# Query rows and decay rows loaded as one partition by DMA and spread to 128 partitions by a GpSimd partition broadcast

A Trainium2 kernel in raw Bass, reviewed for correctness before it was run.

## The reference

~~~python
import jax, jax.numpy as jnp
from jax import lax
import numpy as np
D_MODEL = 1024
BATCH = 1
SEQ = 256
DEPTH = 1
DEC_BATCH = 8
DEC_SEQ = 1
PAST_LEN = 1024
PAGE_SIZE = 128
ATT_HEADS = 8
ATT_HD = D_MODEL // ATT_HEADS
ATT_W = ATT_HEADS * ATT_HD
ROT_DIM = ATT_HD // 4
ROPE_THETA = 500000.0
MOBA_BLOCK = 256
MOBA_TOPK = 3
Q_BLOCK = 64
ML_HEADS = 4
ML_HD = D_MODEL // ML_HEADS
ML_W = ML_HEADS * ML_HD
ML_CHUNK = 64
EPS = 1e-6
SPLIT_SIZES = (ATT_W, ATT_W, ATT_W, ATT_W, ML_W, ML_W, ML_W, ML_W, ML_W, D_MODEL, D_MODEL, ML_HEADS, ML_HEADS)
PROJ_W = 4 * ATT_W + 5 * ML_W + 2 * D_MODEL + 2 * ML_HEADS
kernel_name = 'moba_mlstm_parallel_hybrid_step'
def rms_norm(x, w):
    xf = x.astype(jnp.float32)
    y = xf * lax.rsqrt(jnp.mean(xf * xf, axis=-1, keepdims=True) + EPS)
    return (y * w.astype(jnp.float32)).astype(x.dtype)
def partial_rope(x, pos):
    half = ROT_DIM // 2
    inv = ROPE_THETA ** (-(jnp.arange(half, dtype=jnp.float32) * 2.0) / ROT_DIM)
    ang = pos.astype(jnp.float32)[:, None] * inv[None, :]
    cos, sin = jnp.cos(ang)[:, None, :], jnp.sin(ang)[:, None, :]
    xf = x.astype(jnp.float32)
    x1, x2 = xf[..., :half], xf[..., half:ROT_DIM]
    out = jnp.concatenate([x1 * cos - x2 * sin, x2 * cos + x1 * sin, xf[..., ROT_DIM:]], axis=-1)
    return out.astype(x.dtype)
def branch_inputs(x, pos, norm_w, w_in, b_gates, q_norm_w, k_norm_w):
    B, S, _ = x.shape
    xn = rms_norm(x, norm_w)
    points, acc = [], 0
    for s in SPLIT_SIZES[:-1]:
        acc += s
        points.append(acc)
    aq, ak, av, az, mq, mk, mv, mo, mz, ga, gm, mi, mf = jnp.split(xn @ w_in, points, axis=-1)
    aq = partial_rope(rms_norm(aq.reshape(B, S, ATT_HEADS, ATT_HD), q_norm_w), pos)
    ak = partial_rope(rms_norm(ak.reshape(B, S, ATT_HEADS, ATT_HD), k_norm_w), pos)
    av = av.reshape(B, S, ATT_HEADS, ATT_HD)
    mq = mq.reshape(B, S, ML_HEADS, ML_HD).transpose(0, 2, 1, 3)
    mk = mk.reshape(B, S, ML_HEADS, ML_HD).transpose(0, 2, 1, 3) * (ML_HD ** -0.5)
    mv = mv.reshape(B, S, ML_HEADS, ML_HD).transpose(0, 2, 1, 3)
    gates = jnp.concatenate([mi, mf], axis=-1).astype(jnp.float32) + b_gates.astype(jnp.float32)
    ig = gates[..., :ML_HEADS].transpose(0, 2, 1)
    lf = jax.nn.log_sigmoid(gates[..., ML_HEADS:]).transpose(0, 2, 1)
    return aq, ak, av, az, mq, mk, mv, ig, lf, mo, mz, ga, gm
def moba_prompt(q, k, v):
    B, S, H, hd = q.shape
    nb = -(-S // MOBA_BLOCK)
    pad = ((0, 0), (0, nb * MOBA_BLOCK - S), (0, 0), (0, 0))
    k_blk = jnp.pad(k.astype(jnp.float32), pad).reshape(B, nb, MOBA_BLOCK, H, hd)
    v_blk = jnp.pad(v.astype(jnp.float32), pad).reshape(B, nb, MOBA_BLOCK, H, hd)
    qf = q.astype(jnp.float32)
    k_mean = jnp.mean(k_blk, axis=2)
    gate = jnp.einsum('bshd,bnhd->bhsn', qf, k_mean)
    q_block = jnp.arange(S) // MOBA_BLOCK
    gate = jnp.where(jnp.arange(nb)[None, :] < q_block[:, None], gate, -jnp.inf)
    top = min(MOBA_TOPK, nb)
    _, sel = lax.top_k(gate, top)
    valid = sel < q_block[None, None, :, None]
    k_bh = k_blk.transpose(0, 3, 1, 2, 4)
    v_bh = v_blk.transpose(0, 3, 1, 2, 4)
    nqb = S // Q_BLOCK
    def to_items(t):
        t = jnp.moveaxis(t.reshape(B, H, nqb, Q_BLOCK, *t.shape[3:]), 2, 1)
        return t.reshape(B * nqb, H, Q_BLOCK, *t.shape[4:])
    items = (to_items(qf.transpose(0, 2, 1, 3)), to_items(sel), to_items(valid),
             jnp.repeat(jnp.arange(B, dtype=jnp.int32), nqb), jnp.tile(jnp.arange(nqb, dtype=jnp.int32), B))
    h_ix = jnp.arange(H)[:, None, None]
    k_local = jnp.arange(MOBA_BLOCK)
    q_local = jnp.arange(Q_BLOCK)
    scale = hd ** -0.5
    n_sel = top * MOBA_BLOCK
    def attend(item):
        qi, si, vi, b, qb = item
        kb, vb = k_bh[b], v_bh[b]
        k_sel, v_sel = kb[h_ix, si], vb[h_ix, si]
        s_sel = jnp.einsum('hqd,hqjkd->hqjk', qi, k_sel) * scale
        s_sel = jnp.where(vi[..., None], s_sel, -jnp.inf).reshape(H, Q_BLOCK, n_sel)
        own = (qb * Q_BLOCK) // MOBA_BLOCK
        k_own, v_own = kb[:, own], vb[:, own]
        s_own = jnp.einsum('hqd,hkd->hqk', qi, k_own) * scale
        causal = own * MOBA_BLOCK + k_local[None, :] <= qb * Q_BLOCK + q_local[:, None]
        s_own = jnp.where(causal, s_own, -jnp.inf)
        p = jax.nn.softmax(jnp.concatenate([s_sel, s_own], axis=-1), axis=-1)
        p_sel = p[..., :n_sel].reshape(H, Q_BLOCK, top, MOBA_BLOCK)
        return jnp.einsum('hqjk,hqjkd->qhd', p_sel, v_sel) + jnp.einsum('hqk,hkd->qhd', p[..., n_sel:], v_own)
    out = lax.map(attend, items)
    return out.reshape(B, S, H, hd).astype(q.dtype)
def moba_sample(q, k_new, v_new, cache_k, cache_v, page_table):
    DB, DS, H, hd = q.shape
    n_pages = page_table.shape[1]
    ppb = MOBA_BLOCK // PAGE_SIZE
    n_full = (n_pages * PAGE_SIZE) // MOBA_BLOCK
    own_page0 = n_full * ppb
    scale = hd ** -0.5
    qf = q.astype(jnp.float32)
    parts = []
    if n_full > 0:
        k_full = cache_k[page_table[:, :own_page0]].astype(jnp.float32)
        k_mean = jnp.mean(k_full.reshape(DB, n_full, MOBA_BLOCK, H, hd), axis=2)
        gate = jnp.einsum('bqhd,bnhd->bhqn', qf, k_mean)
        top = min(MOBA_TOPK, n_full)
        _, sel = lax.top_k(gate, top)
        logical = sel[..., None] * ppb + jnp.arange(ppb)
        phys = page_table[jnp.arange(DB)[:, None, None, None, None], logical]
        h_ix = jnp.arange(H)[None, :, None, None, None]
        k_sel = cache_k[phys, :, h_ix, :].reshape(DB, H, DS, top * MOBA_BLOCK, hd)
        v_sel = cache_v[phys, :, h_ix, :].reshape(DB, H, DS, top * MOBA_BLOCK, hd)
        parts.append((jnp.einsum('bqhd,bhqkd->bhqk', qf, k_sel.astype(jnp.float32)) * scale, v_sel, True))
    if n_pages > own_page0:
        k_own = cache_k[page_table[:, own_page0:]].reshape(DB, -1, H, hd)
        v_own = cache_v[page_table[:, own_page0:]].reshape(DB, -1, H, hd)
        parts.append((jnp.einsum('bqhd,bkhd->bhqk', qf, k_own.astype(jnp.float32)) * scale, v_own, False))
    s_new = jnp.einsum('bqhd,bkhd->bhqk', qf, k_new.astype(jnp.float32)) * scale
    s_new = jnp.where(jnp.tril(jnp.ones((DS, DS), dtype=bool)), s_new, -jnp.inf)
    parts.append((s_new, v_new, False))
    p = jax.nn.softmax(jnp.concatenate([s for s, _, _ in parts], axis=-1), axis=-1)
    out = jnp.zeros((DB, DS, H, hd), jnp.float32)
    off = 0
    for s, vals, per_query in parts:
        w = s.shape[-1]
        pb = p[..., off:off + w]
        off += w
        if per_query:
            out = out + jnp.einsum('bhqk,bhqkd->bqhd', pb, vals.astype(jnp.float32))
        else:
            out = out + jnp.einsum('bhqk,bkhd->bqhd', pb, vals.astype(jnp.float32))
    return out.astype(q.dtype)
def mlstm_chunk(carry, chunk):
    c_prev, n_prev, m_prev = (t.astype(jnp.float32) for t in carry)
    q, k, v, ig, lf = (t.astype(jnp.float32) for t in chunk)
    L = q.shape[2]
    b = jnp.cumsum(lf, axis=-1)
    causal = jnp.tril(jnp.ones((L, L), dtype=bool))
    log_w = jnp.where(causal, b[..., :, None] - b[..., None, :] + ig[..., None, :], -jnp.inf)
    log_inter = b + m_prev[..., None]
    m_t = jnp.maximum(log_inter, jnp.max(log_w, axis=-1))
    w_intra = jnp.exp(log_w - m_t[..., None])
    w_inter = jnp.exp(log_inter - m_t)
    s = jnp.einsum('bhtd,bhsd->bhts', q, k) * w_intra
    num = w_inter[..., None] * jnp.einsum('bhtd,bhde->bhte', q, c_prev) + jnp.einsum('bhts,bhse->bhte', s, v)
    den = w_inter * jnp.einsum('bhtd,bhd->bht', q, n_prev) + jnp.sum(s, axis=-1)
    h = num / jnp.maximum(jnp.abs(den), jnp.exp(-m_t))[..., None]
    m_new = m_t[..., -1]
    a_prev = jnp.exp(b[..., -1] + m_prev - m_new)
    a_s = jnp.exp(b[..., -1:] - b + ig - m_new[..., None])
    c_new = a_prev[..., None, None] * c_prev + jnp.einsum('bhs,bhsd,bhse->bhde', a_s, k, v)
    n_new = a_prev[..., None] * n_prev + jnp.einsum('bhs,bhsd->bhd', a_s, k)
    return (c_new, n_new, m_new), h
def mlstm_prompt(q, k, v, ig, lf):
    B, H, S, dk = q.shape
    dv = v.shape[-1]
    nc = S // ML_CHUNK
    def chunks(t):
        return jnp.moveaxis(t.reshape(B, H, nc, ML_CHUNK, *t.shape[3:]), 2, 0)
    init = (jnp.zeros((B, H, dk, dv), jnp.float32), jnp.zeros((B, H, dk), jnp.float32), jnp.zeros((B, H), jnp.float32))
    state, h = lax.scan(mlstm_chunk, init, (chunks(q), chunks(k), chunks(v), chunks(ig), chunks(lf)))
    h = jnp.moveaxis(h, 0, 2).reshape(B, H, S, dv).transpose(0, 2, 1, 3)
    return h, state
def merge_branches(x, attn, az, h, mo, mz, ga, gm, mh_norm_w, w_proj_attn, w_proj_mlstm, w_out):
    B, S, _ = x.shape
    h = h.astype(x.dtype).reshape(B, S, ML_W) * jax.nn.sigmoid(mo)
    h = rms_norm(h.reshape(B, S, ML_HEADS, ML_HD), mh_norm_w).reshape(B, S, ML_W)
    y_att = (attn.reshape(B, S, ATT_W) * jax.nn.silu(az)) @ w_proj_attn
    y_ml = (h * jax.nn.silu(mz)) @ w_proj_mlstm
    return x + (jax.nn.sigmoid(ga) * y_att + jax.nn.sigmoid(gm) * y_ml) @ w_out
def setup_inputs(seed: int = 0) -> dict:
    key = jax.random.key(seed)
    ks = jax.random.split(key, 20)
    n_pages = PAST_LEN // PAGE_SIZE
    n_used = DEC_BATCH * n_pages
    n_pool = (n_used * 5) // 4
    nrm = jax.random.normal
    page_table = jax.random.permutation(ks[0], n_pool)[:n_used].reshape(DEC_BATCH, n_pages).astype(jnp.int32)
    b_gates = jnp.concatenate([0.1 * nrm(ks[1], (DEPTH, ML_HEADS)), 3.0 + 0.5 * nrm(ks[2], (DEPTH, ML_HEADS))], axis=-1)
    return {
        'x_prompt': nrm(ks[3], (BATCH, SEQ, D_MODEL), jnp.float32),
        'x_sample': nrm(ks[4], (DEC_BATCH, DEC_SEQ, D_MODEL), jnp.float32),
        'cache_k': nrm(ks[5], (DEPTH, n_pool, PAGE_SIZE, ATT_HEADS, ATT_HD), jnp.float32),
        'cache_v': nrm(ks[6], (DEPTH, n_pool, PAGE_SIZE, ATT_HEADS, ATT_HD), jnp.float32),
        'page_table': page_table,
        'state_mlstm_C': 0.05 * nrm(ks[7], (DEPTH, DEC_BATCH, ML_HEADS, ML_HD, ML_HD), jnp.float32),
        'state_mlstm_n': 0.1 * nrm(ks[8], (DEPTH, DEC_BATCH, ML_HEADS, ML_HD), jnp.float32),
        'state_mlstm_m': 0.5 * nrm(ks[9], (DEPTH, DEC_BATCH, ML_HEADS), jnp.float32),
        'norm_w': 1.0 + 0.02 * nrm(ks[10], (DEPTH, D_MODEL), jnp.float32),
        'w_in': nrm(ks[11], (DEPTH, D_MODEL, PROJ_W), jnp.float32) * D_MODEL ** -0.5,
        'b_gates': b_gates,
        'q_norm_w': 1.0 + 0.02 * nrm(ks[12], (DEPTH, ATT_HD), jnp.float32),
        'k_norm_w': 1.0 + 0.02 * nrm(ks[13], (DEPTH, ATT_HD), jnp.float32),
        'mh_norm_w': 1.0 + 0.02 * nrm(ks[14], (DEPTH, ML_HD), jnp.float32),
        'w_proj_attn': nrm(ks[15], (DEPTH, ATT_W, D_MODEL), jnp.float32) * ATT_W ** -0.5,
        'w_proj_mlstm': nrm(ks[16], (DEPTH, ML_W, D_MODEL), jnp.float32) * ML_W ** -0.5,
        'w_out': nrm(ks[17], (DEPTH, D_MODEL, D_MODEL), jnp.float32) * D_MODEL ** -0.5,
    }
def reference(x_prompt, x_sample, cache_k, cache_v, page_table, state_mlstm_C, state_mlstm_n, state_mlstm_m,
              norm_w, w_in, b_gates, q_norm_w, k_norm_w, mh_norm_w, w_proj_attn, w_proj_mlstm, w_out):
    S = x_prompt.shape[1]
    DS = x_sample.shape[1]
    past = page_table.shape[1] * PAGE_SIZE
    pos_p = jnp.arange(S, dtype=jnp.int32)
    pos_s = past + jnp.arange(DS, dtype=jnp.int32)
    st_dtype = state_mlstm_C.dtype
    y_p, y_s = x_prompt, x_sample
    k_p, v_p, c_p, n_p, m_p = [], [], [], [], []
    k_s, v_s, c_s, n_s, m_s = [], [], [], [], []
    for l in range(DEPTH):
        aq, ak, av, az, mq, mk, mv, ig, lf, mo, mz, ga, gm = branch_inputs(
            y_p, pos_p, norm_w[l], w_in[l], b_gates[l], q_norm_w[l], k_norm_w[l])
        attn = moba_prompt(aq, ak, av)
        h, (c_new, n_new, m_new) = mlstm_prompt(mq, mk, mv, ig, lf)
        y_p = merge_branches(y_p, attn, az, h, mo, mz, ga, gm, mh_norm_w[l], w_proj_attn[l], w_proj_mlstm[l], w_out[l])
        k_p.append(ak); v_p.append(av); c_p.append(c_new); n_p.append(n_new); m_p.append(m_new)
        aq, ak, av, az, mq, mk, mv, ig, lf, mo, mz, ga, gm = branch_inputs(
            y_s, pos_s, norm_w[l], w_in[l], b_gates[l], q_norm_w[l], k_norm_w[l])
        attn = moba_sample(aq, ak, av, cache_k[l], cache_v[l], page_table)
        (c_new, n_new, m_new), h = mlstm_chunk((state_mlstm_C[l], state_mlstm_n[l], state_mlstm_m[l]), (mq, mk, mv, ig, lf))
        h = h.transpose(0, 2, 1, 3)
        y_s = merge_branches(y_s, attn, az, h, mo, mz, ga, gm, mh_norm_w[l], w_proj_attn[l], w_proj_mlstm[l], w_out[l])
        k_s.append(ak); v_s.append(av); c_s.append(c_new); n_s.append(n_new); m_s.append(m_new)
    return (y_p, y_s,
            jnp.stack(k_p), jnp.stack(v_p), jnp.stack(c_p).astype(st_dtype), jnp.stack(n_p).astype(st_dtype), jnp.stack(m_p).astype(st_dtype),
            jnp.stack(k_s), jnp.stack(v_s), jnp.stack(c_s).astype(st_dtype), jnp.stack(n_s).astype(st_dtype), jnp.stack(m_s).astype(st_dtype))
_drawn_inputs = setup_inputs
def setup_inputs(seed=0):
    import zlib
    import numpy as np
    out = dict(_drawn_inputs(seed))
    spreads = {}
    factors = {'cache_k': 3.907,
     'cache_v': 3.163,
     'q_norm_w': 8.0,
     'k_norm_w': 7.568,
     'mh_norm_w': 23.896}
    for name, (base, spread) in spreads.items():
        noise = np.random.default_rng([zlib.crc32(name.encode()), seed]).standard_normal(out[name].shape)
        drawn = base * np.exp(spread * noise) if base else spread * noise
        out[name] = __import__('jax').numpy.asarray(drawn.astype(out[name].dtype))
    for name, factor in factors.items():
        out[name] = (out[name] * factor).astype(out[name].dtype)
    return out
~~~

## The kernel before

This version passed the check below.

Parts that the change does not touch are left out, as marked.

~~~python
from contextlib import ExitStack
import numpy as np
import concourse.bass as bass
from concourse import mybir
F32 = mybir.dt.float32
F32R = mybir.dt.float32r
I32 = mybir.dt.int32
ALU = mybir.AluOpType
ACT = mybir.ActivationFunctionType
AX = mybir.AxisListType
ds = bass.ds
P = 128
LO = 32
D = 1024
SEQ = 256
NB = 8
T = SEQ + NB
KC = D // P
HEADS = 8
HD = 128
MH = 4
MHD = 256
EC = MHD // P
PAST = 1024
PAGE = 128
PAGES = PAST // PAGE
BLOCK = 256
PPB = BLOCK // PAGE
NBLK = PAST // BLOCK
TOPK = 3
ROT = HD // 4
THETA = 500000.0
EPS = 1e-6
SCALE = HD ** -0.5
BIG = 1e30
AQ, AK, AV, AZ, MQ, MK, MV, MO, MZ, GA, GM, GATES = (D * i for i in range(12))
GROUPS = [AK, MQ, MK, MV, AV, MO, AZ, MZ]
CHUNKS = 2 * len(GROUPS)
WRAW = 3
WSPLIT = 4
AHEAD = 3
LOW = AHEAD - 1
KSLOTS = 4
VSLOTS = 4
CSLOTS = NB
OUTER = 3
JOBS = 4
C_ID, C_ONE, C_EPS, C_PICK, C_PICKB, C_FIRST = 0, 128, 256, 257, 273, 288
C_ROT, C_MASK, C_TRIT, C_COS, C_SIN, C_RANK, C_END = (
    288, 416, 800, 928, 928 + T, 928 + 2 * T, 928 + 2 * T + 32)
GW = LO + MH
VG = 4
VW = D // VG
VC = 32
BODY = JOBS * CHUNKS
LAST = BODY + 5 * KC
START, PERIOD = 1, 9
SUMS, SELECT, SHIFT, EXP, VALUES, TOTAL, GATHER, COLUMNS, OUT = 8, 9, 10, 11, 12, 14, 19, 20, 21
def due(g, lag):
    b, left = divmod(g - START - lag, PERIOD)
    return b if left == 0 and 0 <= b < NB else None
def key_page(g):
    b, pg = divmod(g - START, PERIOD)
    return b * PAGES + pg if 0 <= b < NB and pg < PAGES else None
def value_pair(g):
    for p in range(PAGES // 2):
        b = due(g, VALUES + 2 * p)
        if b is not None:
# ... lines 69 to 82 left out
def build(nc, a, o):
    ctx = ExitStack()
    with ctx:
        def sb(name, shape, dt=F32):
            return ctx.enter_context(nc.sbuf_tensor(name, shape, dt))
        def sem(name):
            return ctx.enter_context(nc.semaphore(name))
# ... lines 90 to 100 left out
        eye2 = sb("eye2", [LO + NB, NB], F32R)
        ptab = sb("ptab", [1, NB * PAGES], I32)
        qbc_at = nc.sbuf_base
        qbc = sb("qbc", [P, 2, D])
        ctmp_at = nc.sbuf_base
        ctmp = sb("ctmp", [P, OUTER, EC, MHD])
# ... lines 107 to 131 left out
        nnew = sb("nnew", [1, MHD])
        sco = sb("sco", [P, 2, PAGES, HEADS])
        prob = sb("prob", [P, 2, PAGES * HEADS + VC])
        mlg2_at = nc.sbuf_base
        mlg2 = sb("mlg2", [P, 2, KC, T], F32R)
# ... lines 137 to 164 left out
        pj = [ctx.enter_context(nc.psum_tensor(f"pj{i}", [P, 512], F32)) for i in range(2)]
        wk = [ctx.enter_context(nc.psum_tensor(f"wk{i}", [P, 512], F32)) for i in range(4)]
        pa = [ctx.enter_context(nc.psum_tensor(f"pa{i}", [P, 512], F32)) for i in range(2)]
# ... lines 168 to 177 left out
        sin = cst[:, C_SIN:C_SIN + T]
        rank0 = cst[:, C_RANK:C_RANK + 32].rearrange("p (n h) -> p n h", n=NBLK)
        normw, qkw, mhw = cols[:, 0:KC], cols[:, KC:KC + 2], cols[:, KC + 2:KC + 2 + EC]
        epsc = cst[:, C_EPS:C_EPS + 1]
        pick = cst[:, C_PICK:C_PICK + 2 * HEADS].rearrange("p (c h) -> p c h", c=2)
        pickb = cst[:, C_PICKB:C_PICKB + NB]
        ones_w = ones
        rawT = sq
        wt, sw = decay[:, 0, :], decay[:, 1, :]
        emt, dn = floor[:, 0, :], floor[:, 1, :]
        cnew = va
        mvs = zraw[0:NB, 0, 0, 0:MHD]
        probs = prob[:, :, 0:PAGES * HEADS].rearrange("p o (a h) -> p o a h", a=PAGES)
        gr = zraw[0:MH].rearrange("p a c t -> p (a c) t")
        epi = zraw[:, 0, :, :].rearrange("p c t -> p (c t)")[:, 0:512].rearrange("p (i n) -> p i n", i=8)
        xT = mlg
        xsq = kpages[:, 0:3, :].rearrange("p a d -> p (a d)")[:, 0:KC * T].rearrange("p (k t) -> p k t", k=KC)
        att2, mrg2 = xn2, mlg2
        yout = xsq
        boot, boot_c, boot_r, boot_n, boot_g = sem("boot"), sem("boot_c"), sem("boot_r"), sem("boot_n"), sem("boot_g")
        boot_x = [sem(f"boot_x{i}") for i in range(2)]
        xsq_act, xsq_dve, xn_ready = sem("xsq_act"), sem("xsq_dve"), sem("xn_ready")
        n_ps, n_ready = sem("n_ps"), sem("n_ready")
        row_put, row_load, q_put = sem("row_put"), sem("row_load"), sem("q_put")
        qload = [sem(f"qload{i}") for i in range(2)]
        wload = [sem(f"wload{i}") for i in range(WRAW)]
        whi_ready, wlo_ready = sem("whi_ready"), sem("wlo_ready")
        kload = [sem(f"kload{i}") for i in range(KSLOTS)]
        vload = [sem(f"vload{i}") for i in range(VSLOTS)]
        cload = [sem(f"cload{i}") for i in range(CSLOTS // 2)]
        cstore = [sem(f"cstore{i}") for i in range(CSLOTS // 2)]
        k_used, v_used = sem("k_used"), sem("v_used")
        dve_step, act_step = sem("dve_step"), sem("act_step")
        gate_ps, gate_raw, gate_e, gate_ln = sem("gate_ps"), sem("gate_raw"), sem("gate_e"), sem("gate_ln")
        lf_ready, rows_ready, gtr_ps, wN_in, wN_ready, gexp_ready, bcg_ps = (
            sem("lf_ready"), sem("rows_ready"), sem("gtr_ps"), sem("wN_in"), sem("wN_ready"), sem("gexp_ready"), sem("bcg_ps"))
        xss_ps, xrs, qs_ps, q_ready, qs_ready, boot_done = (
            sem("xss_ps"), sem("xrs"), sem("qs_ps"), sem("q_ready"), sem("qs_ready"), sem("boot_done"))
        xhi_ready, xlo_ready = sem("xhi_ready"), sem("xlo_ready")
        proj, norm_ps, mktr_ps, st_ps, mvtr_ps, g_ps, avtr_ps, den_ps, num_ps = (
            sem(n) for n in "proj norm_ps mktr_ps st_ps mvtr_ps g_ps avtr_ps den_ps num_ps".split())
        qc_ps, vbc_ps, cn_ps, l_ps, pv_ps, sc_ps, acct_ps, ptr_ps, pvh_ps, hst_ps, mln_ps = (
            sem(n) for n in "qc_ps vbc_ps cn_ps l_ps pv_ps sc_ps acct_ps ptr_ps pvh_ps hst_ps mln_ps".split())
        evac, rs_ready, w_ready, ctmp_ready, prob_ready, cn_ready, att_exp, sig_ready, pT_ready, sqh_ready, mrs_ready = (
            sem(n) for n in "evac rs_ready w_ready ctmp_ready prob_ready cn_ready att_exp sig_ready pT_ready sqh_ready mrs_ready".split())
        kT_ready, mk_ready, wl_ready, mv_ready, qm_ready, sw_ready, vnat_ready, g_read, mx_ready = (
            sem(n) for n in "kT_ready mk_ready wl_ready mv_ready qm_ready sw_ready vnat_ready g_read mx_ready".split())
        va_ready, h_ready, pm_ready, c_ready, l_read, accr_ready, smax_ready, acc_ready, p_ready, qc_read, hs_ready, attg_ready, hst_read, hmo_ready, mlg_ready, nso_ready, silu_ready = (
            sem(n) for n in "va_ready h_ready pm_ready c_ready l_read accr_ready smax_ready acc_ready p_ready qc_read hs_ready attg_ready hst_read hmo_ready mlg_ready nso_ready silu_ready".split())
# ... lines 227 to 231 left out
        q_dram = nc.dram_tensor("q_dram", (NB, D), F32, kind="Internal").ap()
        rows_dram = nc.dram_tensor("rows_dram", (MH, 2 * SEQ), F32, kind="Internal").ap()
        block = ctx.enter_context(nc.Block())
        @block.sync
        def _(sp):
# ... lines 237 to 258 left out
            load_queries(3)
            for j in range(JOBS):
                for k in range(len(GROUPS)):
                    load_w(4 + 8 * j + k)
# ... lines 263 to 269 left out
            for m in range(5):
                for q in range(4):
                    load_w(36 + 4 * m + q)
                if m == 3:
                    sp.wait_ge(k_used, KSLOTS + NB * PAGES)
                    sp.wait_ge(c_ready, NB * JOBS)
                    sp.dma_start(xres[:, :, :].rearrange("p k t -> p (k t)"), a["tokens"]).then_inc(xres_load, 16)
            for first, last in ((0, 2), (2, 4), (4, 6), (6, 7), (7, 8)):
                sp.wait_ge(ep_y, last)
                sp.dma_start(o["y"][:, first * T:last * T], yout[:, first:last, :].rearrange("p k t -> p (k t)")).then_inc(st_y, 16)
            sp.wait_ge(st_y, 16 * 5)
            sp.wait_ge(st_k, 16 * JOBS)
            sp.wait_ge(st_v, 16 * JOBS)
            sp.wait_ge(st_c, 16 * JOBS)
            sp.wait_ge(st_n, 16 * JOBS)
            sp.wait_ge(st_ns, 16)
            sp.wait_ge(st_misc, 16 * 4)
            for s in cstore:
                sp.wait_ge(s, 16 * JOBS)
        @block.gpsimd
        def _(pool):
            pool.dma_start(ptab[:, :], a["page_table"].rearrange("(o b) n -> o (b n)", o=1)).then_inc(table_load, 16)
            pool.wait_ge(table_load, 16)
            def page(cache, tile, s, used):
                phys = pool.value_load(ptab[0:1, ds(s, 1)], min_val=0, max_val=cache.shape[1] - 1)
                pool.wait_ge(used, s + 1)
                src = cache[0, ds(phys, 1)].rearrange("o t h d -> t (o h d)")
                return pool.dma_start(tile, src)
            def keys(s):
                page(a["cache_k"], kpages[:, s % KSLOTS, :], s, k_used).then_inc(kload[s % KSLOTS], 16)
            def values(s):
                page(a["cache_v"], vpages[:, s % VSLOTS, :], s, v_used).then_inc(vload[s % VSLOTS], 16)
            def queries(b):
                if b >= 2:
                    pool.wait_ge(k_used, KSLOTS + PAGES * (b - 1))
                pool.dma_start(qbc[:, b % 2, :], q_dram[b:b + 1, :].broadcast_to([P, D])).then_inc(qload[b % 2], 16)
            def decay_rows(j):
                if j:
                    pool.wait_ge(n_ps, j)
                    pool.wait_ge(va_ready, j)
                    pool.wait_ge(h_ready, j)
                pool.dma_start(wt[:, 0:SEQ], rows_dram[j:j + 1, 0:SEQ].broadcast_to([P, SEQ])).then_inc(row_load, 16)
                pool.dma_start(emt, rows_dram[j:j + 1, SEQ:2 * SEQ].broadcast_to([P, SEQ])).then_inc(row_load, 16)
            pool.wait_ge(proj, 2)
            for s in range(KSLOTS):
                keys(s)
            for s in range(VSLOTS):
                values(s)
            pool.wait_ge(rows_ready, 1)
            pool.dma_start(rows_dram, rows[:, :, :].rearrange("p a t -> p (a t)")).then_inc(row_put, 16)
            pool.wait_ge(row_put, 16)
            decay_rows(0)
            pool.wait_ge(qs_ready, 2)
            pool.dma_start(q_dram, qs[:, :]).then_inc(q_put, 16)
            pool.wait_ge(q_put, 16)
            queries(0)
            queries(1)
            for g in range(LAST):
                b = due(g, SELECT)
                if b is not None:
                    pool.wait_ge(mx_ready, b + 1)
                    nc.gpsimd.partition_all_reduce(gm[:, b % 2, :], mx[:, b % 2, :], P, bass.bass_isa.ReduceOp.max).then_inc(gmax_ready, 1)
                s = key_page(g)
                if s is not None:
                    if s + KSLOTS < NB * PAGES:
                        keys(s + KSLOTS)
                    if s % PAGES == 0 and 2 <= s // PAGES + 1 < NB:
                        queries(s // PAGES + 1)
                pair = value_pair(g)
                if pair is not None:
                    for s in range(pair[0] * PAGES + 2 * pair[1] + VSLOTS, pair[0] * PAGES + 2 * pair[1] + VSLOTS + 2):
                        if s < NB * PAGES:
                            values(s)
                if g % CHUNKS == 13 and g // CHUNKS + 1 < JOBS:
                    decay_rows(g // CHUNKS + 1)
        @block.tensor
        def _(pe):
            mm = nc.tensor.matmul
            def tr(out, in_, rows_):
                return nc.tensor.transpose(out, in_, ident[0:rows_, 0:rows_])
            pe.wait_ge(boot_c, 16)
            for k in range(KC):
                pe.wait_ge((xsq_act, xsq_dve)[k // 2 % 2], k // 4 + 1)
                last = mm(wk[0][:, 0:T], ones, xsq[:, k, :], start=(k == 0), stop=(k == KC - 1))
            last.then_inc(xss_ps, 1)
            pe.wait_ge(boot_g, 32)
            for k in range(KC):
                pe.wait_ge(xn_ready, k + 1)
                last = mm(pa[0][0:GW, 0:T], wg[:, k, :], xT[:, k, :], start=(k == 0), stop=(k == KC - 1))
            last.then_inc(gate_ps, 1)
            def project(bank, n, src, parts=None):
                pe.wait_ge(whi_ready, n + 1)
                q = n % WSPLIT
                for k in range(KC):
                    if parts:
                        pe.wait_ge(parts, k + 1)
                    for g in range(2):
                        mm(bank[:, 0:T], w2[:, q, 0, k, :], src[:, g, k, :], start=(k == 0 and g == 0), stop=False)
                pe.wait_ge(wlo_ready, n + 1)
                for k in range(KC):
# ... lines 370 to 391 left out
            def keys_side(j, i):
                if i in (1, 3):
                    n = i // 2
                    pe.wait_ge(evac, HEADS + j * CHUNKS + n + 1)
                    if n == 0:
                        pe.wait_ge(ctmp_ready, 8 * j - 2) if j else pe.wait_ge(q_ready, HEADS)
# ... lines 398 to 415 left out
                if i == 10:
                    pe.wait_ge(evac, HEADS + j * CHUNKS + 10)
                    pe.wait_ge(mv_ready, 2 * j + 1)
                    for t in range(2):
# ... lines 420 to 431 left out
            def states_side(j, i):
                if i == 6:
                    pe.wait_ge(evac, HEADS + j * CHUNKS + 6)
                    pe.wait_ge(kT_ready, 2 * j + 2)
                    for t in range(2):
# ... lines 437 to 445 left out
                if i == 8:
                    pe.wait_ge(evac, HEADS + j * CHUNKS + 8)
                    pe.wait_ge(mk_ready, j + 1)
                    for t in range(2):
# ... lines 450 to 454 left out
                    for half in range(NB // VG):
                        for d in range(EC):
                            for g in range(VG):
# ... lines 458 to 460 left out
                                mm(wk[1][g * VC:(g + 1) * VC, 0:MHD], qmask[:, d, b * VC:(b + 1) * VC], cslot[:, b, d, :],
                                   start=(half == 0 and d == 0), stop=(half == 1 and d == EC - 1))
                    for d in range(EC):
                        last = mm(wk[1][:, MHD:MHD + 2 * NB], ones, qprod[:, :, d, :], start=(d == 0), stop=(d == EC - 1))
                    last.then_inc(qc_ps, 1)
                if i == 9:
# ... lines 467 to 470 left out
                    for t in range(2):
                        col = SEQ - 1 if t == 0 else 383
                        last = mm(wk[3][0:1, MHD:2 * MHD], wt[:, col:col + 1], mk_nat[:, t, :], start=(t == 0), stop=(t == 1))
                    last.then_inc(n_ps, 1)
                if i == 10:
# ... lines 476 to 495 left out
                if i in (11, 12, 13, 14):
# ... lines 497 to 507 left out
                    for n in range(2):
                        last = mm(bank[:, n * MHD:(n + 1) * MHD], eye2[:, 2 * pair + n:2 * pair + n + 1].broadcast_to([LO + NB, P]),
                                  mvs2[:, :], start=True, stop=True)
                    last.then_inc(vbc_ps, 1)
# ... lines 512 to 517 left out
            def cache_side(g):
                b = due(g, SUMS)
                if b is not None:
                    pe.wait_ge(k_used, KSLOTS + PAGES * (b + 1))
                    pe.wait_ge(l_read, b)
                    mm(page_sums[b % 2], ones, sco[:, b % 2].rearrange("p a h -> p (a h)"), start=True, stop=True).then_inc(g_ps, 1)
# ... lines 524 to 531 left out
                if b is not None:
                    pe.wait_ge(g_read, b + 1)
                    pe.wait_ge(acc_ready, b)
                    mm(page_sums[b % 2], ones, prob[:, b % 2, 0:PAGES * HEADS], start=True, stop=True).then_inc(l_ps, 1)
                pair = value_pair(g)
                if pair is not None:
# ... lines 538 to 541 left out
                    for pg in (2 * pair[1], 2 * pair[1] + 1):
                        pe.wait_ge(vload[pg % VSLOTS], 16 * (2 * b + pg // VSLOTS + 1))
                        for q in range(VG):
                            first = pg * HEADS + q * (HEADS // VG)
                            last = mm(pv[q * VC:(q + 1) * VC, 0:VW], prob[:, b % 2, first:first + VC],
                                      vpages[:, pg % VSLOTS, q * VW:(q + 1) * VW], start=(pg == 0), stop=(pg == PAGES - 1))
                        last.then_inc(v_used, 1)
            for g in range(BODY):
# ... lines 550 to 560 left out
                if g == 3:
                    pe.wait_ge(gexp_ready, 1)
                    mm(pa[0][:, 64:64 + 96], ones[0:NB, 0:P], gexp[:, :, :].rearrange("p a b -> p (a b)"), start=True, stop=True)\
                        .then_inc(bcg_ps, 1)
                keys_side(g // CHUNKS, g % CHUNKS)
                states_side(g // CHUNKS, g % CHUNKS)
                cache_side(g)
            banks = [pj[0], pj[1], wk[1], wk[2]]
# ... lines 569 to 571 left out
            for i in range(5 * KC):
# ... lines 573 to 575 left out
                elif i == 2:
                    pe.wait_ge(attg_ready, 2 * JOBS)
                elif i == 3:
                    pe.wait_ge(ctmp_ready, NB * JOBS)
                else:
                    b = i - 4
# ... lines 582 to 591 left out
        def _(act):
            A = nc.scalar.activation
# ... lines 594 to 662 left out
            def output_gate(j):
                act.wait_ge(evac, HEADS + (j + 1) * CHUNKS)
                A(zsig[:, 1], zraw[:, 1], ACT.Sigmoid).then_inc(sig_ready, 1)
                act.wait_ge(mln_ps, j + 1)
                act.wait_ge(kT_ready, 2 * j + 2)
                inv_rms(wk[3][:, 0:T], rs[:, 0, :], MHD).then_inc(mrs_ready, 1)
            for g in range(BODY):
# ... lines 670 to 676 left out
                if i == 1:
                    act.wait_ge(wl_ready, j + 1)
                    u = [uT[:, t, j:j + 1] for t in range(2)]
                    A(emt, emt, ACT.Exp)
                    A(wt[:, 0:SEQ], wt[:, 0:SEQ], ACT.Exp, bias=u[0])
                    A(wt[:, SEQ:384], wt[:, SEQ:384], ACT.Exp, bias=u[1]).then_inc(w_ready, 1)
                if i in (2, 4):
                    n2 = i // 2 - 1
# ... lines 685 to 758 left out
                if i == 15:
                    store_states(j, 1)
                if i == 0 and j:
                    store_states(j - 1, 2)
                if i == 1 and j:
                    store_states(j - 1, 3)
            banks = [pj[0], pj[1], wk[1], wk[2]]
            for i in range(5 * KC):
# ... lines 767 to 770 left out
                if i == 0:
                    output_gate(JOBS - 1)
                    store_states(JOBS - 1, 2)
                if i == 1:
                    store_states(JOBS - 1, 3)
                b = due(BODY + i, EXP)
                if b is not None:
                    cache_probs(b)
                if i in (3, 5):
                    for s in cstore:
                        act.wait_ge(s, 16 * JOBS)
                    act.wait_ge(mlg_ready, JOBS)
                    part = slice(0, 4) if i == 3 else slice(4, 8)
                    A(mlg2[:, 0, part], mlg[:, part, :], ACT.Copy).then_inc(a2_hi, 1)
                if i == 5:
                    act.wait_ge(ep_dve, 1)
                    act.dma_start(o["k_s"], kTs[:, :, :].rearrange("p h b -> p (h b)")).then_inc(st_misc, 16)
                    act.dma_start(o["v_s"], vTs[:, :, :].rearrange("p h b -> p (h b)")).then_inc(st_misc, 16)
                    act.wait_ge(nso_ready, JOBS)
                    act.dma_start(o["n_s"], nT[:, :, :, :].rearrange("p j c b -> p (j c b)")).then_inc(st_ns, 16)
                    act.wait_ge(st_k, 16 * JOBS)
                if i == 14:
                    act.wait_ge(ep_dve, 3)
# ... lines 794 to 805 left out
        def _(dve):
            V = nc.vector
# ... lines 808 to 818 left out
            for odd in range(2):
                ch.link(V.tensor_scalar(prob[:, odd, PAGES * HEADS:], cst[:, 0:VC], 0.0, None, ALU.mult))
            for d in range(EC):
                ch.link(V.tensor_scalar(qmask[:, d], cst[:, 0:NB * VC], 0.0, None, ALU.mult))
# ... lines 823 to 849 left out
            for h in range(HEADS):
# ... lines 851 to 855 left out
                if h == 1:
                    dve.wait_ge(gate_ln, 1)
                    ch.link(V.tensor_scalar(gr[:, 1, :], gr[:, 1, :], 0.0, None, ALU.min))
                    ch.link(V.tensor_tensor(gr[:, 1, :], gr[:, 1, :], gr[:, 3, :], ALU.subtract))
                    ch.link(V.tensor_tensor_scan(gr[:, 3, 0:SEQ], ones[0:MH, 0:1].broadcast_to([MH, SEQ]), gr[:, 1, 0:SEQ], 0.0, ALU.mult, ALU.add))
                if h == 2:
                    ch.link(V.tensor_tensor(gr[:, 2, 0:SEQ], gr[:, 0, 0:SEQ], gr[:, 3, 0:SEQ], ALU.subtract))
                    ch.link(V.tensor_tensor_scan(gr[:, 5, 0:SEQ], ones[0:MH, 0:1].broadcast_to([MH, SEQ]), gr[:, 2, 0:SEQ], 0.0, ALU.mult, ALU.max))
                    ch.link(V.tensor_tensor(gr[:, 4, 0:SEQ], gr[:, 3, 0:SEQ], gr[:, 5, 0:SEQ], ALU.add))
                if h == 3:
# ... lines 866 to 874 left out
            def opening(g):
                if g == 0:
                    for half in range(2):
                        dve.wait_ge(qs_ps, half + 1)
                        V.tensor_copy(qs[:, half * 512:(half + 1) * 512], (pa[1], wk[2])[half][0:NB, :]).then_inc(qs_ready, 1)
                    dve.wait_ge(gtr_ps, 1)
                    ch.step(V.tensor_copy(uT[:, :, :], pa[0][:, 0:2 * MH]))
                    ch.link(V.tensor_copy(gN[:, 0:2, :], pa[0][0:NB, 2 * MH:4 * MH]))
                    dve.wait_ge(boot_n, 32)
                    ch.link(V.tensor_tensor(gN[:, 2, :], gN[:, 1, :], mstate[:, :], ALU.add))
                    ch.link(V.tensor_tensor(msnew[:, :], gN[:, 2, :], gN[:, 0, :], ALU.max))
                    ch.step(V.tensor_tensor(gN[:, 3, :], gN[:, 2, :], msnew[:, :], ALU.subtract))
                    ch.step(V.tensor_tensor(gN[:, 4, :], gN[:, 0, :], msnew[:, :], ALU.subtract))
                    V.tensor_scalar(gN[:, 5, :], msnew[:, :], -1.0, None, ALU.mult).then_inc(wN_in, 1)
                if g == 2:
                    dve.wait_ge(wN_ready, 1)
                    V.tensor_tensor(gexp[:, :, :], wN[:, :, :].rearrange("p g h -> p (g h)").unsqueeze(2).broadcast_to([NB, 12, NB]),
                                    ident[0:NB, 0:NB].unsqueeze(1).broadcast_to([NB, 12, NB]), ALU.mult).then_inc(gexp_ready, 1)
                if g == 4:
                    dve.wait_ge(bcg_ps, 1)
                    ch.link(V.tensor_copy(bcg[:, :, :, :], pa[0][:, 64:160]))
                    dve.sem_inc(boot_done, 1)
            def score_page(s):
                b, pg = s // PAGES, s % PAGES
                if pg == 0:
                    dve.wait_ge(qload[b % 2], 16 * (b // 2 + 1))
                dve.wait_ge(kload[s % KSLOTS], 16 * (s // KSLOTS + 1))
                for h in range(HEADS):
                    k = kpages[:, s % KSLOTS, h * HD:(h + 1) * HD]
                    last = V.tensor_tensor_reduce(k, k, qbc[:, b % 2, h * HD:(h + 1) * HD], 1.0, 0.0, ALU.mult, ALU.add,
                                                  sco[:, b % 2, pg, h:h + 1])
                last.then_inc(k_used, 1)
            def select(b):
                odd = b % 2
                g4, rk, cmp, cap = (gsm[:, i, :].rearrange("p (n h) -> p n h", n=NBLK) for i in range(4))
                dve.wait_ge(g_ps, b + 1)
                V.tensor_reduce(g4, page_sums[odd].rearrange("p (n q h) -> p n h q", n=NBLK, q=PPB), AX.X, ALU.add).then_inc(g_read, 1)
                dve.wait_ge(g_read, b + 1)
                prev = rank0
                for k in range(1, NBLK):
                    n = NBLK - k
                    ch.link(V.tensor_tensor(cmp[:, 0:n], g4[:, 0:n], g4[:, k:NBLK], ALU.is_ge))
                    if k == 1:
                        ch.step(V.tensor_copy(rk[:, 0:1], prev[:, 0:1]))
                        ch.link(V.tensor_tensor(rk[:, k:NBLK], prev[:, k:NBLK], cmp[:, 0:n], ALU.add))
                    else:
                        ch.link(V.tensor_tensor(rk[:, k:NBLK], rk[:, k:NBLK], cmp[:, 0:n], ALU.add))
                    ch.link(V.tensor_tensor(rk[:, 0:n], rk[:, 0:n], cmp[:, 0:n], ALU.subtract))
                ch.link(V.tensor_scalar(cmp, rk, float(TOPK), 2 * BIG, ALU.is_lt, ALU.mult))
                ch.link(V.tensor_scalar(cap, cmp, -BIG, None, ALU.add))
                s4 = sco[:, odd].rearrange("p (n q) h -> p n q h", q=PPB)
                ch.link(V.tensor_tensor(s4, s4, cap.unsqueeze(2).broadcast_to([P, NBLK, PPB, HEADS]), ALU.min))
                V.tensor_reduce(mx[:, odd, :], sco[:, odd].rearrange("p a h -> p h a"), AX.X, ALU.max).then_inc(mx_ready, 1)
            def cache_side(g):
# ... lines 929 to 932 left out
                if b is not None:
                    dve.wait_ge(gmax_ready, b + 1)
                    if b >= 2:
                        dve.wait_ge(l_ps, b - 1)
                        dve.wait_ge(v_used, VSLOTS + PAGES * (b - 1))
                    ch.step(V.tensor_copy(gmax[:, b, :], gm[:, b % 2, :]))
                    V.tensor_tensor(probs[:, b % 2], sco[:, b % 2],
                                    gm[:, b % 2, :].unsqueeze(1).broadcast_to([P, PAGES, HEADS]), ALU.subtract).then_inc(pm_ready, 1)
                b = due(g, TOTAL + 1)
                if b is not None:
                    dve.wait_ge(l_ps, b + 1)
                    V.tensor_reduce(lsum[:, b, :], page_sums[b % 2].rearrange("p (a h) -> p h a", a=PAGES), AX.X, ALU.add).then_inc(l_read, 1)
                b = due(g, GATHER)
                if b is not None:
                    dve.wait_ge(v_used, VSLOTS + PAGES * (b + 1))
                    if b:
                        dve.wait_ge(acct_ps, b)
# ... lines 950 to 954 left out
            def keys_side(j, i):
# ... lines 956 to 972 left out
                    n = i // 2 - 3
                    dve.wait_ge(att_exp, 2 * j + n + 1)
                    ch.link(V.reciprocal(rsum[:, n, :], rsum[:, n, :]))
                    ch.step(V.tensor_scalar(att[:, n, 0:P], att[:, n, 0:P], rsum[:, n, 0:1], None, ALU.mult))
                    V.tensor_scalar(att[:, n, P:384], att[:, n, P:384], rsum[:, n, 1:2], None, ALU.mult).then_inc(p_ready, 1)
                if i == 10:
                    dve.wait_ge(evac, HEADS + j * CHUNKS + 10)
                    ch.step(V.tensor_copy(vTs[:, 2 * j:2 * j + 2, :], vT[:, :, SEQ:T]))
                if i == 14:
                    dve.wait_ge(sig_ready, 3 * j + 2)
                    V.tensor_tensor(zraw[:, 0], zraw[:, 0], zsig[:, 0], ALU.mult).then_inc(silu_ready, 1)
                    dve.wait_ge(silu_ready, j + 1)
                    ch.step(V.tensor_copy(qT[:, 2 * j:2 * j + 2, SEQ:T], zraw[:, 0, :, SEQ:T]))
                    for n in range(2):
                        dve.wait_ge(pvh_ps, j + 1)
                        V.tensor_tensor(qT[:, 2 * j + n, 0:SEQ], wk[1][:, n * SEQ:(n + 1) * SEQ],
                                        zraw[:, 0, n, 0:SEQ], ALU.mult).then_inc(attg_ready, 1)
            def new_states(j, bs):
                for b in bs:
                    dve.wait_ge(ctmp_ready, NB * j + b + 1)
                    V.scalar_tensor_tensor(out=cslot[:, b], in0=cslot[:, b], scalar=bcg[:, 0, j, b:b + 1],
                                           in1=ctmp[:, (NB * j + b) % OUTER], op0=ALU.mult, op1=ALU.add).then_inc(c_ready, 1)
            def states_side(j, i):
                if i == 0:
                    dve.wait_ge(row_load, 32 * (j + 1))
                    ch.step(V.tensor_tensor(wt[:, 0:P], wt[:, 0:P], triT, ALU.add))
                    V.tensor_tensor(wt[:, SEQ:384], wt[:, P:SEQ], triT, ALU.add).then_inc(wl_ready, 1)
                if i == 6:
                    dve.wait_ge(evac, HEADS + j * CHUNKS + 6)
                    for half in range(NB // VG):
                        ch.step(V.tensor_copy(qmask[:, :, ds(half * (VG * VC + 1), VG, step=VC)], mqT[:, :, SEQ + half * VG:SEQ + (half + 1) * VG]))
                    ch.step(V.tensor_tensor(qprod[:, 0], nT[:, j, :, :], mqT[:, :, SEQ:T], ALU.mult))
                    ch.step(V.tensor_tensor(kc[:, :, :], mkT[:, :, SEQ:T], bcg[:, 1, j, :].unsqueeze(1).broadcast_to([P, EC, NB]), ALU.mult))
                    V.tensor_tensor(qprod[:, 1], mkT[:, :, SEQ:T], mqT[:, :, SEQ:T], ALU.mult).then_inc(qm_ready, 1)
                    ch.join()
                    ch.link(V.tensor_tensor(nT[:, j, :, :], nT[:, j, :, :], bcg[:, 0, j, :].unsqueeze(1).broadcast_to([P, EC, NB]), ALU.mult))
                    V.tensor_tensor(nT[:, j, :, :], nT[:, j, :, :], kc[:, :, :], ALU.add).then_inc(nso_ready, 1)
                if i == 8:
                    dve.wait_ge(st_ps, j + 1)
                    dve.wait_ge(w_ready, j + 1)
                    V.tensor_tensor(sw, wk[3][:, 0:384], wt, ALU.mult).then_inc(sw_ready, 1)
                if i == 9:
                    dve.wait_ge(qc_ps, j + 1)
                    qn, qk = wk[1][:, MHD:MHD + NB], wk[1][:, MHD + NB:MHD + 2 * NB]
                    w_old, w_new, m_exp = (bcg[:, x, j, :] for x in range(3))
                    ch.step(V.tensor_copy(qcs[:, :], wk[1][:, 0:MHD]))
                    ch.step(V.tensor_tensor(sst[:, 0], qk, w_new, ALU.mult))
                    V.tensor_tensor(sst[:, 1], qn, w_old, ALU.mult).then_inc(qc_read, 1)
                    dve.wait_ge(qc_read, j + 1)
# ... lines 1022 to 1024 left out
                    ch.step(V.tensor_tensor(sst[:, 2], sst[:, 1], m_exp, ALU.max))
                    ch.step(V.tensor_scalar(va[:, 0, :], mv_nat[:, 0, :], wt[:, SEQ - 1:SEQ], None, ALU.mult))
                    ch.join()
                    ch.step(V.scalar_tensor_tensor(out=sst[:, 2], in0=sst[:, 1], scalar=-1.0, in1=sst[:, 2], op0=ALU.mult, op1=ALU.max))
                    V.tensor_scalar(va[:, 1, :], mv_nat[:, 1, :], wt[:, 383:384], None, ALU.mult).then_inc(va_ready, 1)
                    ch.join()
                    ch.link(V.reciprocal(sst[:, 2], sst[:, 2]))
# ... lines 1032 to 1036 left out
                if i == 11:
                    dve.wait_ge(den_ps, j + 1)
                    ch.link(V.tensor_tensor(dn, wk[3][:, 0:SEQ], emt, ALU.max))
                    ch.link(V.scalar_tensor_tensor(out=dn, in0=wk[3][:, 0:SEQ], scalar=-1.0, in1=dn, op0=ALU.mult, op1=ALU.max))
                    ch.link(V.reciprocal(dn, dn))
                    dve.wait_ge(num_ps, j + 1)
                    V.tensor_tensor(hT[:, :, 0:SEQ], wk[1][:, :].rearrange("p (e t) -> p e t", e=EC),
                                    dn.unsqueeze(1).broadcast_to([P, EC, SEQ]), ALU.mult).then_inc(h_ready, 1)
                    by_sample = [sst[:, x].unsqueeze(1).broadcast_to([P, EC, NB]) for x in (3, 4)]
                    dve.wait_ge(hst_ps, j + 1)
                    V.tensor_tensor(hT[:, :, SEQ:T], state_out.rearrange("p (e b) -> p e b", e=EC), by_sample[0],
# ... lines 1048 to 1072 left out
            for g in range(BODY):
                j, i = g // CHUNKS, g % CHUNKS
                if i == 0:
                    split_lo(HEADS + g + LOW)
# ... lines 1077 to 1086 left out
            E = [epi[:, i, :].rearrange("p (h b) -> p h b", h=HEADS) for i in range(8)]
# ... lines 1088 to 1108 left out
            for i in range(5 * KC + 1):
# ... lines 1110 to 1116 left out
                if i == 0:
                    round_end(JOBS - 1)
                if i == 2:
                    V.tensor_tensor(E[0], qTs[:, :, :], kTs[:, :, :], ALU.mult).then_inc(ep_dve, 1)
# ... lines 1121 to 1180 left out
_INS = ["cache_k", "cache_v", "page_table", "state_mlstm_m"]
_OUTS = [("y", (P, KC * T)), ("k_p", (JOBS, P, 2, SEQ)), ("v_p", (JOBS, P, 2 * 256)),
# ... lines 1183 to 1185 left out
def weight_pairs(w_in, w_proj_mlstm, w_proj_attn, w_out):
    cuts = [w_in[:, AQ + 256 * n:AQ + 256 * (n + 1)] for n in range(4)]
    cuts += [w_in[:, g + 256 * j:g + 256 * (j + 1)] for j in range(JOBS) for g in GROUPS]
    for w in (w_in[:, GA:GA + D], w_in[:, GM:GM + D], w_proj_mlstm, w_proj_attn, w_out):
        cuts += [w[:, 256 * n:256 * (n + 1)] for n in range(4)]
    return np.stack([c.reshape(KC, P, 256).transpose(1, 0, 2).reshape(P, KC * 256) for c in cuts])
def kernel(**inputs):
# ... lines 1193 to 1196 left out
    for name in _INS:
        x = np.ascontiguousarray(inputs[name])
        arrays[f"in_{name}"] = x
        a[name] = nc.dram_tensor(f"in_{name}", x.shape, mybir.dt.from_np(x.dtype), kind="ExternalInput").ap()
# ... lines 1201 to 1203 left out
    C = np.ascontiguousarray(inputs["state_mlstm_C"])[0].reshape(NB, MH, EC, P, MHD)
# ... lines 1205 to 1215 left out
    for name, x in laid_out.items():
        x = np.ascontiguousarray(x)
        arrays[f"in_{name}"] = x
        a[name] = nc.dram_tensor(f"in_{name}", x.shape, F32, kind="ExternalInput").ap()
    for name, shape in _OUTS:
        o[name] = nc.dram_tensor(f"out_{name}", shape, F32, kind="ExternalOutput").ap()
# ... lines 1222 to 1235 left out
~~~

## The change

The kernel used to fill `qbc`, `wt` and `emt` with DMAs that read one DRAM row 128 times through `broadcast_to([P, ...])`. This version moves each row once, into partition 0, and lets `nc.gpsimd.partition_broadcast` copy it to the other partitions, which removes most of that DMA traffic. Issue and spread are separate steps on the GpSimd stream, so a row's DMA can fly while the engine does other work. The consumers on VectorE now wait on the broadcasts (`q_spread`, `row_spread`) instead of on the DMAs.

~~~diff
--- before.py
+++ after.py
@@ -198,9 +198,9 @@
         boot_x = [sem(f"boot_x{i}") for i in range(2)]
         xsq_act, xsq_dve, xn_ready = sem("xsq_act"), sem("xsq_dve"), sem("xn_ready")
         n_ps, n_ready = sem("n_ps"), sem("n_ready")
         row_put, row_load, q_put = sem("row_put"), sem("row_load"), sem("q_put")
-        qload = [sem(f"qload{i}") for i in range(2)]
+        q_row, q_spread, row_spread = sem("q_row"), sem("q_spread"), sem("row_spread")
         wload = [sem(f"wload{i}") for i in range(WRAW)]
         whi_ready, wlo_ready = sem("whi_ready"), sem("wlo_ready")
         kload = [sem(f"kload{i}") for i in range(KSLOTS)]
         vload = [sem(f"vload{i}") for i in range(VSLOTS)]
@@ -301,16 +301,23 @@
                 page(a["cache_v"], vpages[:, s % VSLOTS, :], s, v_used).then_inc(vload[s % VSLOTS], 16)
             def queries(b):
                 if b >= 2:
                     pool.wait_ge(k_used, KSLOTS + PAGES * (b - 1))
-                pool.dma_start(qbc[:, b % 2, :], q_dram[b:b + 1, :].broadcast_to([P, D])).then_inc(qload[b % 2], 16)
+                pool.dma_start(qbc[0:1, b % 2, :], q_dram[b:b + 1, :]).then_inc(q_row, 16)
+            def spread_queries(b):
+                pool.wait_ge(q_row, 16 * (b + 1))
+                nc.gpsimd.partition_broadcast(qbc[:, b % 2, :], qbc[0:1, b % 2, :]).then_inc(q_spread, 1)
             def decay_rows(j):
                 if j:
                     pool.wait_ge(n_ps, j)
                     pool.wait_ge(va_ready, j)
                     pool.wait_ge(h_ready, j)
-                pool.dma_start(wt[:, 0:SEQ], rows_dram[j:j + 1, 0:SEQ].broadcast_to([P, SEQ])).then_inc(row_load, 16)
-                pool.dma_start(emt, rows_dram[j:j + 1, SEQ:2 * SEQ].broadcast_to([P, SEQ])).then_inc(row_load, 16)
+                pool.dma_start(wt[0:1, 0:SEQ], rows_dram[j:j + 1, 0:SEQ]).then_inc(row_load, 16)
+                pool.dma_start(emt[0:1, :], rows_dram[j:j + 1, SEQ:2 * SEQ]).then_inc(row_load, 16)
+            def spread_rows(j):
+                pool.wait_ge(row_load, 32 * (j + 1))
+                nc.gpsimd.partition_broadcast(wt[:, 0:SEQ], wt[0:1, 0:SEQ]).then_inc(row_spread, 1)
+                nc.gpsimd.partition_broadcast(emt, emt[0:1, :]).then_inc(row_spread, 1)
             pool.wait_ge(proj, 2)
             for s in range(KSLOTS):
                 keys(s)
             for s in range(VSLOTS):
@@ -318,13 +325,16 @@
             pool.wait_ge(rows_ready, 1)
             pool.dma_start(rows_dram, rows[:, :, :].rearrange("p a t -> p (a t)")).then_inc(row_put, 16)
             pool.wait_ge(row_put, 16)
             decay_rows(0)
+            spread_rows(0)
             pool.wait_ge(qs_ready, 2)
             pool.dma_start(q_dram, qs[:, :]).then_inc(q_put, 16)
             pool.wait_ge(q_put, 16)
             queries(0)
             queries(1)
+            spread_queries(0)
+            spread_queries(1)
             for g in range(LAST):
                 b = due(g, SELECT)
                 if b is not None:
                     pool.wait_ge(mx_ready, b + 1)
@@ -334,15 +344,19 @@
                     if s + KSLOTS < NB * PAGES:
                         keys(s + KSLOTS)
                     if s % PAGES == 0 and 2 <= s // PAGES + 1 < NB:
                         queries(s // PAGES + 1)
+                    if s % PAGES == 2 and 2 <= s // PAGES + 1 < NB:
+                        spread_queries(s // PAGES + 1)
                 pair = value_pair(g)
                 if pair is not None:
                     for s in range(pair[0] * PAGES + 2 * pair[1] + VSLOTS, pair[0] * PAGES + 2 * pair[1] + VSLOTS + 2):
                         if s < NB * PAGES:
                             values(s)
                 if g % CHUNKS == 13 and g // CHUNKS + 1 < JOBS:
                     decay_rows(g // CHUNKS + 1)
+                if g % CHUNKS == 14 and g // CHUNKS + 1 < JOBS:
+                    spread_rows(g // CHUNKS + 1)
         @block.tensor
         def _(pe):
             mm = nc.tensor.matmul
             def tr(out, in_, rows_):
@@ -896,9 +910,9 @@
                     dve.sem_inc(boot_done, 1)
             def score_page(s):
                 b, pg = s // PAGES, s % PAGES
                 if pg == 0:
-                    dve.wait_ge(qload[b % 2], 16 * (b // 2 + 1))
+                    dve.wait_ge(q_spread, b + 1)
                 dve.wait_ge(kload[s % KSLOTS], 16 * (s // KSLOTS + 1))
                 for h in range(HEADS):
                     k = kpages[:, s % KSLOTS, h * HD:(h + 1) * HD]
                     last = V.tensor_tensor_reduce(k, k, qbc[:, b % 2, h * HD:(h + 1) * HD], 1.0, 0.0, ALU.mult, ALU.add,
@@ -993,9 +1007,9 @@
                     V.scalar_tensor_tensor(out=cslot[:, b], in0=cslot[:, b], scalar=bcg[:, 0, j, b:b + 1],
                                            in1=ctmp[:, (NB * j + b) % OUTER], op0=ALU.mult, op1=ALU.add).then_inc(c_ready, 1)
             def states_side(j, i):
                 if i == 0:
-                    dve.wait_ge(row_load, 32 * (j + 1))
+                    dve.wait_ge(row_spread, 2 * (j + 1))
                     ch.step(V.tensor_tensor(wt[:, 0:P], wt[:, 0:P], triT, ALU.add))
                     V.tensor_tensor(wt[:, SEQ:384], wt[:, P:SEQ], triT, ALU.add).then_inc(wl_ready, 1)
                 if i == 6:
                     dve.wait_ge(evac, HEADS + j * CHUNKS + 6)
~~~

## The check

The check is the build for the chip, then a run in the instruction-level simulator with its race detector on. The run must end, and the outputs must be finite and agree with the reference within bounds. The ways it can end:

A. it passes
B. a data race: two accesses to the same memory (SBUF, PSUM or DRAM) that nothing orders, a PSUM bank conflict among them
C. a semaphore race: a wait that different increments can meet, or an increment or clear that is not ordered with a wait and can change what the wait sees
D. deadlock or hang: instructions wait on each other for ever, whether the build finds the cycle, the simulator stops, or the run times out
E. NaN or inf turns up in an output or on the way
F. wrong values: finite, but they differ from the reference by more than the check allows
G. a read of memory that was never written or still holds another tile's data, or an access out of bounds
H. the build refuses the kernel: no space, an operand or instruction that the hardware rules do not allow, or a check of the builder such as low-precision accumulation
I. the chip stops the program with an error

## The review, before the run

**Decay rows, data.** `decay_rows(j)` issues two DMAs, each adding 16 to `row_load`. `spread_rows(j)` waits for `32 * (j + 1)`. Rounds do not overlap, so this is the full count of everything issued and no partial mix can meet it. Safe.

**Decay rows, consumers.** Each round adds 2 to `row_spread`, and VectorE waits for `2 * (j + 1)`. ScalarE's `A(emt, emt, ACT.Exp)` waits for `wl_ready`, which VectorE raises after that wait, so it is ordered transitively.

**Decay rows, reuse.** The broadcasts rewrite all 128 partitions of `wt` and `emt`. They follow, in GpSimd program order, the waits on `n_ps`, `va_ready` and `h_ready` in `decay_rows(j)`. These are the same guards the wide DMA had. Safe.

**Query buffer, reuse.** `queries(b)` for b >= 2 waits for `k_used >= KSLOTS + PAGES * (b - 1)`, so batch b-2 is fully scored before its half of `qbc` is overwritten. Scoring of b-2 began only after its spread, so the older broadcast is finished too. Safe.

**`q_spread`.** One engine increments it in order, once per batch, and `score_page` waits for `b + 1`. Safe.

**`q_row`, steady state.** For b >= 2, `queries(b)` is issued at `s % PAGES == 0` and `spread_queries(b)` at `s % PAGES == 2`. The next `queries` comes six pages later. When the wait for `16 * (b + 1)` runs, exactly b+1 DMAs have been issued, so the wait needs every increment. Safe.

**`q_row`, start.** This place deserves the least trust. The prologue runs `queries(0)`, `queries(1)`, `spread_queries(0)`, `spread_queries(1)`. Both DMAs add 16 to the same `q_row`, with no wait between them. The first spread then waits for `q_row >= 16` while up to 32 increments are in flight.

The Trainium skill's DMA page says the 16 counts separate SDMA engines that finish independently. It gives this very case: two in-flight DMAs on one semaphore can meet the first DMA's threshold with a mixture of both. Eight from row 0 and eight from row 1 would do. Being on one GpSimd queue does not order their completions.

The broadcast could therefore read `qbc[0:1, 0, :]` before row 0 has landed. The second spread, at 32, is sound. The old code avoided the ambiguity with `qload[b % 2]`, one semaphore per half; `kload` and `vload` still follow that per-slot rule. A race detector should object at this wait, even if simulated timing would deliver row 0 first. The same flaw could instead be named as a data race on `qbc`.

**Deadlock.** `spread_queries(m+1)` runs at page 8m+2, after `keys(8m+6)` is issued. VectorE needs that spread only at page 8(m+1), and its row DMA was issued two trips earlier. `spread_rows` at trip 14 needs only DMAs issued at trip 13, and VectorE needs it at trip 16. No cycle found.

**Operands.** The broadcast reads partition 0 and writes partitions 0 to 127 of the same fp32 region, in place. Source and destination widths agree: 1024 for `qbc`, 256 for `wt[:, 0:SEQ]` and `emt`. The remaining doubt is whether the builder accepts the call without an explicit channel count or with overlapping operands. The kernel already uses the related `partition_all_reduce`.

**Numerics and uninitialised reads.** The broadcast copies fp32 values unchanged, and every partition read later is written by it. No new accumulation.

Chances: A 12%, B 9%, C 66%, D 2%, E 1%, F 1%, G 1%, H 7%, I 1%.

Forecast: C

## The result

The version failed with a semaphore race.

~~~text
SemaphoreRace: Pool (I-367) waits for semaphore $115 q_row >= 16, which can be met by Pool (I-364) (incremented it to 16) and also by Pool (I-365) (incremented it to 32): on hardware the wait may pass after either.
~~~

## The repair

A later version passed the same check. Against the failing version:

~~~diff
--- before.py
+++ after.py
@@ -193,19 +193,20 @@
         xT = mlg
         xsq = kpages[:, 0:3, :].rearrange("p a d -> p (a d)")[:, 0:KC * T].rearrange("p (k t) -> p k t", k=KC)
         att2, mrg2 = xn2, mlg2
         yout = xsq
         boot, boot_c, boot_r, boot_n, boot_g = sem("boot"), sem("boot_c"), sem("boot_r"), sem("boot_n"), sem("boot_g")
         boot_x = [sem(f"boot_x{i}") for i in range(2)]
         xsq_act, xsq_dve, xn_ready = sem("xsq_act"), sem("xsq_dve"), sem("xn_ready")
         n_ps, n_ready = sem("n_ps"), sem("n_ready")
         row_put, row_load, q_put = sem("row_put"), sem("row_load"), sem("q_put")
-        q_row, q_spread, row_spread = sem("q_row"), sem("q_spread"), sem("row_spread")
+        q_row = [sem(f"q_row{i}") for i in range(2)]
+        q_spread, row_spread = sem("q_spread"), sem("row_spread")
         wload = [sem(f"wload{i}") for i in range(WRAW)]
         whi_ready, wlo_ready = sem("whi_ready"), sem("wlo_ready")
         kload = [sem(f"kload{i}") for i in range(KSLOTS)]
         vload = [sem(f"vload{i}") for i in range(VSLOTS)]
         cload = [sem(f"cload{i}") for i in range(CSLOTS // 2)]
         cstore = [sem(f"cstore{i}") for i in range(CSLOTS // 2)]
         k_used, v_used = sem("k_used"), sem("v_used")
         dve_step, act_step = sem("dve_step"), sem("act_step")
         gate_ps, gate_raw, gate_e, gate_ln = sem("gate_ps"), sem("gate_raw"), sem("gate_e"), sem("gate_ln")
@@ -296,21 +297,21 @@
                 src = cache[0, ds(phys, 1)].rearrange("o t h d -> t (o h d)")
                 return pool.dma_start(tile, src)
             def keys(s):
                 page(a["cache_k"], kpages[:, s % KSLOTS, :], s, k_used).then_inc(kload[s % KSLOTS], 16)
             def values(s):
                 page(a["cache_v"], vpages[:, s % VSLOTS, :], s, v_used).then_inc(vload[s % VSLOTS], 16)
             def queries(b):
                 if b >= 2:
                     pool.wait_ge(k_used, KSLOTS + PAGES * (b - 1))
-                pool.dma_start(qbc[0:1, b % 2, :], q_dram[b:b + 1, :]).then_inc(q_row, 16)
+                pool.dma_start(qbc[0:1, b % 2, :], q_dram[b:b + 1, :]).then_inc(q_row[b % 2], 16)
             def spread_queries(b):
-                pool.wait_ge(q_row, 16 * (b + 1))
+                pool.wait_ge(q_row[b % 2], 16 * (b // 2 + 1))
                 nc.gpsimd.partition_broadcast(qbc[:, b % 2, :], qbc[0:1, b % 2, :]).then_inc(q_spread, 1)
             def decay_rows(j):
                 if j:
                     pool.wait_ge(n_ps, j)
                     pool.wait_ge(va_ready, j)
                     pool.wait_ge(h_ready, j)
                 pool.dma_start(wt[0:1, 0:SEQ], rows_dram[j:j + 1, 0:SEQ]).then_inc(row_load, 16)
                 pool.dma_start(emt[0:1, :], rows_dram[j:j + 1, SEQ:2 * SEQ]).then_inc(row_load, 16)
             def spread_rows(j):
~~~

## Why

**The fault.** The version puts every query-row DMA on one semaphore:

`pool.dma_start(qbc[0:1, b % 2, :], q_dram[b:b + 1, :]).then_inc(q_row, 16)`

It waits for a running total:

`pool.wait_ge(q_row, 16 * (b + 1))`

That total identifies row b only if no later row's DMA has been issued when the wait runs. The prologue breaks this. It calls `queries(0)`, `queries(1)`, `spread_queries(0)`, `spread_queries(1)` in that order. Neither of the first two calls waits for anything: the guard in `queries` starts at `b >= 2`.

**The arithmetic.** Only `spread_queries(0)` waits for 16, since `16 * (b + 1)` is 16 at b = 0 alone. At that point two DMAs have been issued, worth 32 in all. The first 16 can be reached by row 0's increments, by row 1's, or by a mixture.

The message says this: the wait for `q_row >= 16` "can be met by" I-364, which took the count to 16, and by I-365, which took it to 32. By those totals I-364 is the DMA of `queries(0)`, I-365 that of `queries(1)`, and I-367 carries the wait of `spread_queries(0)`.

**The waits that were sound.** `spread_queries(1)` waits for 32 when exactly 32 has been issued. For b >= 2, `queries(b)` runs at page 0 of a batch and `spread_queries(b)` at page 2, before the next `queries`. So b + 1 DMAs are outstanding or done, and the wait needs all of them. `row_load` also takes two DMAs at a time, but `32 * (j + 1)` needs both.

**The repair.** Three lines act together. `q_row = [sem(f"q_row{i}") for i in range(2)]` gives each half of `qbc` its own counter. The increment goes to `q_row[b % 2]`. The wait becomes `pool.wait_ge(q_row[b % 2], 16 * (b // 2 + 1))`.

Row 1 can no longer feed the wait for row 0. Within one parity, `queries(b)` comes after `spread_queries(b - 2)` on the GpSimd stream. At each wait, exactly `b // 2 + 1` DMAs have therefore been issued on that semaphore, and all are needed. This removes the ambiguity itself and does more than satisfy the checker. It restores the per-half scheme of the old `qload`.

The new line declaring `q_spread` and `row_spread` only splits the old declaration and has no effect. The broadcasts, the decay-row code and the VectorE waits are unchanged, and the later version passed with them.

A smaller change that should also work is to call `spread_queries(0)` before `queries(1)`. That gives up the overlap of the two loads (not run).

**Not settled.** The run stopped at the semaphore check, so it does not show whether the simulated timing would have produced wrong values.

## On a chip

It could do real harm: the Trainium skill's DMA page says the 16 increments come from SDMA engines that finish independently, and reports stale data on trn2 when two in-flight DMAs shared a semaphore. By the code, an early pass would broadcast whatever partition 0 of `qbc[:, 0, :]` held, and batch 0's scores would be computed from it. No chip run of this kernel is shown.

## The review in hindsight

The review named the fault and its letter. The deciding step was to count what had been issued on `q_row` at each wait separately for the prologue and for the steady state: "The first spread then waits for `q_row >= 16` while up to 32 increments are in flight." Checking only the loop would have shown a sound pattern, because there the next `queries` is issued after the previous spread.

Comparing with the deleted `qload[b % 2]` and the surviving `kload` and `vload` confirmed the point, and the repair follows that scheme. The doubt about the operands of `partition_broadcast` was left open at 7%; the later version passed with the same calls. No real flaw shows.

## What to carry to other kernels

When a change merges per-slot DMA semaphores into one running count, check each wait against the number of DMAs that can have been issued on that semaphore before it passes. A wait that needs fewer than all of them can be met by a mixture, unless an earlier wait has already covered its DMAs. Count the prologue apart from the loop, since that is where several loads are often issued before the first wait. With one semaphore per in-flight slot, still check that a slot's next DMA is issued only after the wait for its last one.
